# A change to a kernel

A Trainium2 kernel in raw Bass. Each change is traced through the code before it is run; then its result is given, and at the end why.

## The inputs

From the reference program:

~~~python
D_MODEL = 1024
BATCH = 1
SEQ = 256
DEPTH = 1
HGRN_EXPAND = 128
HGRN_WIDTH = D_MODEL
HGRN_HEADS = HGRN_WIDTH // HGRN_EXPAND
HGRN_HEAD_V = HGRN_WIDTH // HGRN_HEADS
HGRN_CHUNK = 16
POOL_WINDOWS = (2, 4, 8, 16)
POOL_GROUPS = len(POOL_WINDOWS)
POOL_WIDTH = D_MODEL
POOL_GROUP_DIM = POOL_WIDTH // POOL_GROUPS
D_FF = 4 * D_MODEL
IN_COLS = 4 * HGRN_WIDTH + POOL_WIDTH + 2 * D_MODEL
DEEPNORM_ALPHA = (2.0 * DEPTH) ** 0.25
DEEPNORM_BETA = (8.0 * DEPTH) ** -0.25
LN_EPS = 1e-5
RMS_EPS = 1e-6
N_MEM = 256
EPS = 1e-6
NEG = -1e30
ROPE_THETA = 10000.0
MOBA_HEADS = 8
MOBA_HD = 64
MOBA_WIDTH = MOBA_HEADS * MOBA_HD
MOBA_BLOCK = 256
MOBA_TOPK = 3
Q_CHUNK = 128
GMLP_GROUPS = 8
GMLP_GD = 64
GMLP_WIDTH = GMLP_GROUPS * GMLP_GD
GMLP_CHUNK = 128
N_BRANCH = 2
IN_COLS_2 = 3 * MOBA_WIDTH + 2 * GMLP_WIDTH + N_BRANCH * D_MODEL
XA_HEADS = 4
XA_HD = 128
XA_WIDTH = XA_HEADS * XA_HD
PEER_HEADS = 8
PEER_NKEYS = 128
PEER_N = PEER_NKEYS * PEER_NKEYS
PEER_DQ = 256
def setup_inputs(seed=0):
    out = dict(first_inputs(seed))
    for name, value in second_inputs(seed + 1).items():
        if name != "x":
            out[name + "_2"] = value
    return out
def setup_inputs(seed=0):
    import zlib
    import numpy as np
    out = dict(_drawn_inputs(seed))
    spreads = {}
    factors = {'lb_logits': 3.216,
     'hgrn_norm_g': 3.805,
     'norm_mix_g_2': 4.353,
     'gmlp_norm_g_2': 6.915,
     'norm_xa_g_2': 8.0,
     'norm_mem_g_2': 8.0,
     'norm_ffn_g_2': 27.84,
     'final_g_2': 31.91}
    for name, (base, spread) in spreads.items():
        noise = np.random.default_rng([zlib.crc32(name.encode()), seed]).standard_normal(out[name].shape)
        drawn = base * np.exp(spread * noise) if base else spread * noise
        out[name] = __import__('jax').numpy.asarray(drawn.astype(out[name].dtype))
    for name, factor in factors.items():
        out[name] = (out[name] * factor).astype(out[name].dtype)
    return out
~~~

## The kernel

This version passes the check below. Parts that the changes do not touch are left out, as marked.

~~~python
from contextlib import ExitStack
import numpy as np
import concourse.bass as bass
import concourse.mybir as mybir
P = 128
T = 256
MT = T // P
D = 1024
DC = D // P
HEADS = 8
CH = 16
NCH = T // CH
# ... lines 13 to 35 left out
BLOCK, RING, GROUPS = {}, {}, {}
# ... lines 37 to 46 left out
def half_end(b, h=1):
    return 2 * b + h + 1
def group_end(stage, j):
    nb, ng = GROUPS[stage]
    if ng < nb:
        return half_end(BLOCK[stage] + (nb // ng) * (j + 1) - 1)
    per = ng // nb
    return half_end(BLOCK[stage] + j // per, 1 if per == 1 else (j % per) * 2 // per)
SPLIT, _k = {}, 0
for _n, _p in [("x", 2), ("pooled", 4), ("o", 4), ("m", 4), ("mem", 4), ("ln1", 4), ("h", 16),
# ... lines 57 to 61 left out
for _n, _k in [("kT", 4), ("sc", 4), ("sx", 4), ("U", 2 * NPAIR - 2), ("osum", 1), ("obc", 4), ("memT", 4), ("ln1T", 4),
# ... lines 63 to 80 left out
        self.eng, self.sem, self.n, self.dyn = eng, sem, 0, 0
# ... lines 82 to 111 left out
def build(nc, weights, vecs, consts, xT, x, mem, rows, gws, gbs, subkeys, experts, out):
    ctx = ExitStack()
    with ctx:
# ... lines 115 to 124 left out
        def unit(name, u, shape, dt=F32, off=0):
            size = int(np.prod(shape[1:])) * 4
            o = BASE + SMALL + u * UB + off
            assert o + size <= BASE + SMALL + 24 * UB
            return nc.alloc_sbuf_tensor_at(name, shape, dt, offset=o)
        def sem(name):
            return ctx.enter_context(nc.semaphore(name))
        con = small("con", [P, NCON])
        vec = small("vec", [P, NVEC])
        def C(n):
            o, k = CON[n]
            return con[:, o:o + k]
        ident, ones = C("ident"), C("ones")
        raw = [unit(f"raw{s}", s, [P, DC, 256]) for s in range(4)]
        w_lo = [unit(f"w_lo{s}", s, [P, DC, 256], F32R) for s in range(4)]
        w_hi = [unit(f"w_hi{s}", 4 + s, [P, DC, 256], F32R) for s in range(4)]
# ... lines 141 to 147 stand in the diff
        KE = unit("KE", 16, [P, HEADS, T])
        G = unit("G", 17, [P, HEADS, T])
        EG = unit("EG", 18, [P, HEADS, T])
        KI = unit("KI", 19, [P, HEADS, T])
        VN = unit("VN", 10, [P, MT, HEADS, P])
        KE2 = unit("KE2", 18, [P, HEADS, T])
        KN = unit("KN", 17, [P, MT, HEADS, P])
        PT = unit("PT", 20, [P, MT, HEADS, P])
        S = unit("S", 21, [P, 2, HEADS, P])
        SD = unit("SD", 15, [P, HEADS, P])
        OG = unit("OG", 22, [P, HEADS, T])
        PV = unit("PV", 23, [P, DC, T])
        sumA = unit("sumA", 12, [P, DC, T + 16])
        sumB = unit("sumB", 12, [P, 6, T + 16], off=8 * (T + 16) * 4)
        GA = unit("GA", 19, [P, DC, T])
        GB = unit("GB", 16, [P, DC, T])
        SQ = unit("SQ", 20, [P, HEADS, MT, P])
        DG = unit("DG", 17, [P, HEADS * MT, P])
        MB = unit("MB", 14, [P, DC, T])
        AM = unit("AM", 18, [P, 4, 2, T])
        MEM = unit("MEM", 21, [P, MT, D])
        XR = unit("XR", 23, [P, MT, D])
        LNR = unit("LNR", 22, [P, 2, D])
        HT = pair("HT", 14, FF // P, 18)
# ... lines 172 to 177 stand in the diff
        GA2 = unit("GA2", 14, [P, DC, T])
        GB2 = unit("GB2", 15, [P, DC, T])
        QR = unit("QR", 16, [P, 2, 2, T])
        KR = unit("KR", 16, [P, 2, 2, T], off=4096)
        V2 = unit("V2", 17, [P, MT, 512])
        GU = unit("GU", 17, [P, 4, T], off=4096)
        GV = unit("GV", 18, [P, MT, 512])
        WS = unit("WS", 18, [P, 8, P], off=4096)
        R1 = unit("R1", 9, [P, 2, T])
        R2 = unit("R2", 9, [P, 2, T], off=2048)
        AS = unit("AS", 19, [P, 4, 384])
        ATT = unit("ATT", 20, [P, 4, 384])
        AT = pair("AT", 22, 4, 22, 4096)
        GM = pair("GM", 16, 4, 16, 4096)
        GR = unit("GR", 20, [P, 512], off=6144)
        BS = unit("BS", 19, [P, 4, P], off=6144)
        ZB = unit("ZB", 21, [P, 2, 2, MT, P])
        MA = unit("MA", 9, [P, DC, T])
# ... lines 196 to 199 left out
        AXo = pair("AXo", 12, 4, 12, 4096)
        H4 = unit("H4", 10, [P, DC, T])
        PQW = {j: unit(f"PQW{j}", u, [P, DC, 256])
               for j, u in ((2, 14), (3, 15), (4, 7), (5, 4), (6, 9), (7, 13))}
        QP = unit("QP", 20, [P, 2, T], off=6144)
# ... lines 205 to 207 left out
        XO_END = half_end(PQ0 - 1)
# ... lines 209 to 212 left out
        for n, u, j in ((10, 3, 0), (19, 0, 1), (35, 14, 2), (52, 15, 3), (69, 7, 4), (86, 4, 5), (99, 9, 6),
                        (103, 13, 7), (104, 10, 7)):
            OPENED[n] = (u, half_end(PQ0 + j))
# ... lines 216 to 225 left out
        R = {u: unit(f"R{u}", u, [P, 2 * D]) for u in sorted(_uses)}
        eq0 = unit("eq0", 17, [P, 2, 16, 16], off=4096)
# ... lines 228 to 250 left out
        eq = unit("eq", 20, [P, 2, 16, 16], off=4096)
# ... lines 252 to 260 left out
        psum = ctx.enter_context(nc.psum_tensor("ps", [P, 8, 512], F32))
        def bank(r):
            return psum[:, r % 2, :]
        def aux(a):
            return psum[:, 2 + a % 2, :]
        TURNED = ("ln1T", "h2T")
        def norm_turn(m, q):
            return ("h3Ta", q) if m == 0 else (("h3Tb", "h3Tc")[q], 0)
# ... lines 269 to 275 stand in the diff
        def wait_query(eng, j, m):
            if m:
                eng.wait_ge(gemm_done, half_end(PQ0 + j))
            else:
                eng.wait_ge(half_done, 5 + j)
            return bank(RING["pq"] + QUERIES.index((j, m)))[:, 0:T]
        raw_ready = [sem(f"raw_ready{s}") for s in range(4)]
        hi_ready, lo_ready = sem("hi_ready"), sem("lo_ready")
        split_hi, split_lo = sem("split_hi"), sem("split_lo")
        first_in, gemm_done = sem("first_in"), sem("gemm_done")
        drained = [sem(f"drained{s}") for s in range(2)]
# ... lines 287 to 297 left out
        intra_done, o_done, sq_done, o_var, o_std = (
            sem("intra_done"), sem("o_done"), sem("sq_done"), sem("o_var"), sem("o_std"))
        diag_ready, o_ready, pooled_ready, m_ready = (
            sem("diag_ready"), sem("o_ready"), sem("pooled_ready"), sem("m_ready"))
        mem_sq, mem_ms, mem_sd, mem_z = sem("mem_sq"), sem("mem_ms"), sem("mem_sd"), sem("mem_z")
        ln_var, ln_std, ln_z, ln_op = sem("ln_var"), sem("ln_std"), sem("ln_z"), sem("ln_op")
        x_res = sem("x_res")
# ... lines 305 to 310 stand in the diff
            sem("gv_sq"), sem("gv_ms"), sem("gv_sd"), sem("gv_n"), sem("ws_masked"), sem("gm_ready"))
        m2_ready = sem("m2_ready")
        half_done, xn_sq, xn_ms, xn_sd, xn_r, xn_gain, xt_second = (
            sem("half_done"), sem("xn_sq"), sem("xn_ms"), sem("xn_sd"), sem("xn_r"), sem("xn_gain"),
            sem("xt_second"))
        top_v, top_e, idx_ready = sem("top_v"), sem("top_e"), sem("idx_ready")
        row_in = {u: sem(f"row_in{u}") for u in R}
# ... lines 318 to 323 left out
        def group(eng, stage, j):
            eng.wait_ge(gemm_done, group_end(stage, j))
            return bank(RING[stage] + j)
        def drain(ins, stage, j):
            ins.then_inc(drained[(RING[stage] + j) % 2], 1)
        def wait_drained(eng, stage, j):
            r = RING[stage] + j
            eng.wait_ge(drained[r % 2], r // 2 + 2)
        def wide(eng, stage, n):
            eng.wait_ge(gemm_done, half_end(BLOCK[stage] + WBLOCKS[stage] * (n // 2 + 1) - 1))
            return psum[:, 4 + n, :]
# ... lines 335 to 341 left out
        def has_lo(eng, name, j):
            eng.wait_ge(split_lo, SPLIT[name] + j + 1)
# ... lines 344 to 360 left out
        def v3(ap, n):
            return ap.rearrange("p (a b) -> p a b", a=n)
        block = ctx.enter_context(nc.Block())
        @block.sync
        def _(sp):
            def load_x(h):
                sp.dma_start(XF[:, 4 * h:4 * h + 4, :], xT[:, 4 * h:4 * h + 4, :]).then_inc(x_in[h], 16)
            def load(b, s, after=None):
                if after is not None:
                    sp.wait_ge(gemm_done, after)
# ... lines 371 to 375 left out
            half = DC // 2 * 256
# ... lines 377 to 386 left out
            with sp.Fori(0, BLOCK["xq"] // 4) as i:
                for s in range(4):
                    load(i * 4 + (4 + s), s, i * 8 + half_end(s))
# ... lines 390 to 392 left out
            load(BLOCK["xq"] + 1, (BLOCK["xq"] + 1) % 4, half_end(BLOCK["wo2"] + 1))
# ... lines 394 to 396 left out
            for j in range(2):
                load(BLOCK["xo"] + j, (BLOCK["xo"] + j) % 4, half_end(BLOCK["wo2"] + 2 + j))
# ... lines 399 to 411 left out
        def _(pe):
            def take(s, ready):
                pe.wait_ge(lo_ready, ready)
                return w_hi[s], w_lo[s]
            def free_bank(r):
                pe.wait_ge(drained[r % 2], r // 2 + 1)
            def parts(w, op):
                return ((w[0], op[1]), (w[1], op[0]), (w[0], op[0]))
            def across(dst, w, op, ks, first=True, last=True, k0=0):
                for c in range(2):
                    for i in ks:
                        for n, (a, b) in enumerate(parts(w, op)):
                            mm = pe.matmul(dst[:, c * T:(c + 1) * T], a[:, i, c * P:(c + 1) * P],
# ... lines 425 to 427 left out
                                           skip_group_check=True)
                return mm
            def down(dst, w, op, ks, first=True, last=True, k0=0):
                for m in range(MT):
                    for i in ks:
                        for n, (a, b) in enumerate(parts(w, op)):
                            mm = pe.matmul(dst[:, m * 256:(m + 1) * 256],
# ... lines 435 to 437 left out
                                           skip_group_check=True)
                return mm
            def halves_of(kind, dst, s, op, ready, need=None, first=True, last=True, k0=0, mid=None):
                for h in range(2):
                    if mid and h == 1:
                        mid()
                    w = take(s, ready + h)
                    if need:
                        has_lo(pe, *need[h])
                    kind(dst, w, op, range(4 * h, 4 * h + 4), first and h == 0, last and h == 1, k0
                         ).then_inc(gemm_done, 1)
            def one(stage, j, op, kind, need=None, mid=None):
                r, b = RING[stage] + j, BLOCK[stage] + j
                free_bank(r)
                halves_of(kind, bank(r), b % 4, op, half_end(b, 0), need, mid=mid)
            def query(j, m, hs=(0, 1)):
# ... lines 454 to 456 left out
                for h in hs:
# ... lines 458 to 467 left out
                    if m:
                        mm.then_inc(gemm_done, 1)
# ... lines 470 to 481 left out
            def wide_groups(stage, op, name=None, mid=None):
                for g in range(2):
                    if mid and g == 1:
                        mid()
                    for k in range(WBLOCKS[stage]):
                        b = BLOCK[stage] + WBLOCKS[stage] * g + k
                        for h in range(2):
# ... lines 489 to 491 left out
                            for m in range(MT):
                                for i in (2 * h, 2 * h + 1):
                                    for n, (a, o) in enumerate(parts(w, op)):
                                        mm = pe.matmul(
# ... lines 496 to 499 left out
                                            skip_group_check=True)
                            mm.then_inc(gemm_done, 1)
            def first_of(name):
                return ((name, 1), (name, 3))
            def halves(stage, j, op, kind, need=None):
                b = BLOCK[stage] + j
                for h in range(2):
# ... lines 507 to 511 left out
                    kind(bank(r), w, op, range(4 * h, 4 * h + 4), k0=-4 * h).then_inc(gemm_done, 1)
# ... lines 513 to 555 left out
            def intra(q):
# ... lines 557 to 559 left out
                for h in range(4 * q, 4 * q + 4):
                    dst = psum[:, 4 + h // 2, (h % 2) * T:(h % 2 + 1) * T]
                    for m in range(MT):
                        mm = pe.matmul(dst[:, m * P:(m + 1) * P], VN[:, m, h, :], PT[:, m, h, :],
                                       start=(h % 2 == 0 and m == 0), stop=True,
                                       skip_group_check=True)
                mm.then_inc(intra_done, 1)
            def before(c):
# ... lines 568 to 571 left out
                for h in range(HEADS):
                    t0 = (h % 2) * T + c * PAIR
                    mm = pe.matmul(psum[:, 4 + h // 2, t0:t0 + PAIR], S[:, c % 2, h, :],
                                   Q[:, h, c * PAIR:(c + 1) * PAIR], start=False, stop=True,
                                   skip_group_check=True)
# ... lines 577 to 586 left out
            one("pv", 0, opA, across)
            ke_turn(0)
            ke_turn(1)
            one("pv", 1, opA, across)
            ke_turn(2)
            ke_turn(3)
            one("pv", 2, opA, across)
            scores(0)
            scores(1)
            one("pv", 3, opA, across)
            scores(2)
            scores(3)
            one("og", 0, opA, across)
            cross(0)
            cross(1)
            one("og", 1, opA, across)
            cross(2)
            cross(3)
            one("og", 2, opA, across)
# ... lines 606 to 608 left out
            for n in range(1, NPAIR):
                st, j = [("og", 3), ("ga", 0), ("ga", 1), ("ga", 2), ("ga", 3), ("gb", 0),
                         ("gb", 1)][n - 1]
                one(st, j, opA, across, mid=lambda: before(n))
                if n < NPAIR - 1:
                    adds(n)
            one("gb", 2, opA, across)
# ... lines 616 to 623 left out
            one("gb", 3, opA, across, mid=lambda: head_sums(1).then_inc(aux_done, 1))
            def pool_groups(h):
                b = BLOCK["pool"]
                w = take(b % 4, half_end(b, h))
                for g in (2 * h, 2 * h + 1):
                    has_lo(pe, "pooled", g)
                    r = RING["pool"] + g
                    free_bank(r)
                    mm = across(bank(r), w, opB, range(2 * g, 2 * g + 2))
                mm.then_inc(gemm_done, 1)
# ... lines 634 to 644 left out
            one("wa", 0, opC, across, first_of("o"))
            for j in range(1, 4):
                one("wa", j, opC, across)
# ... lines 648 to 650 left out
            def memory_rest():
                to_across("memT", MEM, 2)
                to_across("memT", MEM, 3)
            wide_groups("wo", opA, "m", memory_rest)
            has_lo(pe, "mem", 3)
            one("xka", 0, opB, across)
            pe.wait_ge(ln_z, 1)
# ... lines 658 to 671 stand in the diff
            def turn_mixed():
                pe.wait_ge(rms_z, 2)
                for j in range(4):
                    to_across("h2T", XN, j)
            one("xkb", 0, opB, across, mid=turn_mixed)
            one("q2", 0, opC, across, first_of("h2"))
            one("q2", 1, opC, across)
            for j in range(2):
                one("k2", j, opC, across)
            for j in range(2):
                one("v2", j, opC, down)
            def att_scores(a):
# ... lines 684 to 687 left out
                for part in range(2):
                    for h in range(4):
                        rw = slice(32 * h, 32 * h + 32)
                        dst = psum[:, 4 + h, :]
                        mm = pe.matmul(dst[:, 0:P], QR[rw, a, part, 0:P], KR[rw, a, part, 0:P],
                                       start=(part == 0), stop=(part == 1), skip_group_check=True)
                        mm = pe.matmul(dst[:, P:3 * P], QR[rw, a, part, P:T], KR[rw, a, part, :],
                                       start=False, stop=(part == 1), skip_group_check=True)
                mm.then_inc(quad_done, 1)
            def att_turn(a):
                pe.wait_ge(att_p, a + 1)
                for h in range(4):
                    for n in range(3):
                        mm = pe.transpose(psum[:, 4 + h, n * P:(n + 1) * P],
                                          AS[:, h, n * P:(n + 1) * P], ident)
                mm.then_inc(quad_done, 1)
            def att_values(a):
# ... lines 705 to 708 left out
                for h in range(4):
# ... lines 710 to 712 left out
                    pe.matmul(o, V2[:, 0, vs], ATT[:, h, 0:T], start=True, stop=False,
                              skip_group_check=True)
                    mm = pe.matmul(o[:, P:T], V2[:, 1, vs], ATT[:, h, T:3 * P], start=False,
                                   stop=True, skip_group_check=True)
                mm.then_inc(aux_done, 1)
            def spatial(n):
                dst = free_aux("z", n)
                for c in range(2):
                    for m in range(MT):
                        for half in range(2):
                            g = 2 * (2 * n + c) + half
                            mm = pe.matmul(dst[64 * half:64 * half + 64,
                                               (c * MT + m) * P:(c * MT + m + 1) * P],
                                           GV[:, m, g * 64:(g + 1) * 64], WS[:, g, :],
                                           start=True, stop=True, skip_group_check=True)
                mm.then_inc(aux_done, 1)
            att_scores(0)
            for j in range(2):
                one("gu", j, opC, across)
            att_turn(0)
            one("gv", 0, opC, down)
            att_scores(1)
            one("gv", 1, opC, down)
            att_values(0)
            one("ga2", 0, opC, across)
            one("ga2", 1, opC, across)
            att_turn(1)
            one("ga2", 2, opC, across)
            att_values(1)
            one("ga2", 3, opC, across)
            one("gb2", 0, opC, across)
            one("gb2", 1, opC, across)
# ... lines 745 to 748 left out
            one("gb2", 2, opC, across)
            one("gb2", 3, opC, across)
            for j in range(2):
                halves("ma", j, AT, across, "at")
            for j in range(2):
                halves("gm", j, GM, across, "gm")
            def side_half(stage, op, g, m, k, h):
                nk = WBLOCKS[stage]
                b = BLOCK[stage] + nk * g + k
                w = take(b % 4, half_end(b, h))
                for i in (2 * h, 2 * h + 1):
                    for n, (a, o) in enumerate(parts(w, op)):
                        mm = pe.matmul(psum[:, 4 + 2 * m + g, :], o[:, 4 * k + i, m * P:(m + 1) * P],
# ... lines 762 to 764 left out
                                       skip_group_check=True)
                if m:
                    mm.then_inc(gemm_done, 1)
# ... lines 768 to 773 left out
            def both_sides(stage, op, name):
                nk = WBLOCKS[stage]
                for k in range(nk):
                    b = BLOCK[stage] + k
                    for h in range(2):
                        w = take(b % 4, half_end(b, h))
                        has_lo(pe, name, 2 * k + h)
                        for m in range(MT):
                            for i in (2 * h, 2 * h + 1):
                                for n, (a, o) in enumerate(parts(w, op)):
                                    mm = pe.matmul(psum[:, 4 + 2 * m, :], o[:, 4 * k + i, m * P:(m + 1) * P],
# ... lines 785 to 787 left out
                                                   skip_group_check=True)
                        mm.then_inc(gemm_done, 1)
# ... lines 790 to 796 left out
            def cross_query(m, pieces):
                r = RING["xq"] + m
                for k, h in pieces:
# ... lines 800 to 810 left out
                    if m:
                        mm.then_inc(gemm_done, 1)
# ... lines 813 to 889 left out
            def sums(it, g):
                m = it // 8
                pe.wait_ge(dg_ready, 8 * it + g + 1)
                for k in range(*PICKS[it][g]):
                    rows_ = wait_row(pe, it, k)
                    for n in range(2):
                        mm = pe.matmul(psum[:, 4 + 2 * m + n, :], DIAG[:, k, :],
                                       rows_[:, D + n * 512:D + (n + 1) * 512],
                                       start=(it % 8 == 0 and k == 0), stop=True,
                                       skip_group_check=True)
# ... lines 900 to 932 left out
        def _(act):
            st = Steps(act, act_step)
            def upper(s, in_at, first=False, halves_=(0, 1)):
                for h in halves_:
                    if h or not first:
                        act.wait_ge(raw_ready[s], in_at)
                    else:
                        act.wait_ge(first_in, 16)
                    act.activation(w_hi[s][:, 4 * h:4 * h + 4, :], raw[s][:, 4 * h:4 * h + 4, :],
                                   ACT.Copy).then_inc(hi_ready, 1)
# ... lines 943 to 950 left out
            def evac(stage, j, dst, func, further=True):
                pb = group(act, stage, j)
                drain(act.activation(dst, v3(pb, 2), func), stage, j)
                if further:
                    ahead(BLOCK[stage] + j + 3)
            def hi_of(j, src, op):
                act.activation(two(op, j)[0], src, ACT.Copy).then_inc(split_hi, 1)
            def hi_turned(name, j, op, gain=None):
                pa = batch(act, name, j)
                if gain is None:
                    return act.activation(two(op, j)[0], v3(pa, 2), ACT.Copy).then_inc(split_hi, 1)
                for c in (2 * j, 2 * j + 1):
                    g = vec[:, VEC[gain] + c:VEC[gain] + c + 1]
                    src = pa[:, (c % 2) * T:(c % 2 + 1) * T]
                    ins = act.activation(op[0][:, c, :], src, ACT.Copy, scale=g)
# ... lines 966 to 986 left out
            for j in range(4):
                evac("pv", j, PV[:, 2 * j:2 * j + 2, :], ACT.Copy)
                for n in (2 * j, 2 * j + 1) if j < 2 else ():
                    pa = batch(act, "kT", n)
                    drain_aux(act.activation(KN[:, n // 2, 4 * (n % 2):4 * (n % 2) + 4, :], v3(pa, 4),
                                             ACT.Copy), "kT", n)
            def after_chunks():
                act.wait_ge(o_done, 1)
                act.activation(SQ[:, :, :, :].rearrange("p h m t -> p (h m t)"),
                               psum[:, 4:8, :].rearrange("p a b -> p (a b)"), ACT.Square
                               ).then_inc(sq_done, 1)
                act.dma_start(MEM[:, :, :], mem.rearrange("(m p) d -> p m d", p=P)).then_inc(mem_in, 16)
                for g in range(4):
                    act.wait_ge(pooled_ready, g + 1)
                    hi_of(g, PV[:, 2 * g:2 * g + 2, :], opB)
            for st_, dst in (("og", OG), ("ga", GA), ("gb", GB)):
# ... lines 1003 to 1005 left out
                for j in range(4):
# ... lines 1007 to 1009 left out
                    if (st_, j) == ("gb", 2):
                        act.wait_ge(o_var, 1)
                        act.activation(st16[:, :], st16[:, :], ACT.Sqrt).then_inc(o_std, 1)
                        has_lo(act, "pooled", 3)
# ... lines 1014 to 1020 left out
            for j in range(4):
                act.wait_ge(o_ready, j + 1)
                hi_of(j, OG[:, 2 * j:2 * j + 2, :], opC)
            ahead(31)
            st.sync()
            act.activation(mrs[:, :], msq[:, :], ACT.Copy).then_inc(mem_sq, 1)
# ... lines 1027 to 1029 left out
            for j in range(4):
                ahead(31 + j)
                act.wait_ge(m_ready, j + 1)
                hi_of(j, AM[:, j], opA)
            for j in range(4):
                hi_turned("memT", j, opB, "memg")
# ... lines 1036 to 1040 left out
            evac("xka", 0, KX[:, 0:2, :], ACT.Copy, further=False)
            for j in range(4):
                act.wait_ge(ln_op, j + 1)
                hi_of(j, LT[:, j % 2], opC)
                if j == 1:
                    ahead(BLOCK["up"] + 2)
            r0, b0 = RING["up"], BLOCK["up"]
# ... lines 1048 to 1061 stand in the diff
            act.dma_start(LNR[:, :, :], rows[2:4, :].partition_broadcast(P)).then_inc(rows_in, 16)
            ahead(BLOCK["xkb"])
            act.wait_ge(ln_var, 2)
            act.activation(rst[:, :], rst[:, :], ACT.Sqrt).then_inc(ln_std, 1)
            def warm(func):
                st.then(act.activation(lbd[:, 2:3], C("zero"), func))
            def root(n):
                act.wait_ge(rms_ms, n)
                act.activation(rst[:, :], rst[:, :], ACT.Sqrt).then_inc(rms_sd, 1)
            def scaled(n):
                act.wait_ge(rms_rst, n)
                act.activation(XN[:, 1, :], XR[:, 1, :], ACT.Copy, scale=rst[:, 1:2]).then_inc(rms_z, 1)
            act.wait_ge(gemm_done, half_end(BLOCK["down"] + 15))
# ... lines 1075 to 1088 left out
            for j in range(2):
                evac("xv", j, VX[:, :, 256 * j:256 * j + 256], ACT.Copy, further=False)
            for j in range(4):
                hi_turned("h2T", j, opC, "mixg")
                if j == 1:
                    ahead(BLOCK["q2"] + 1)
            evac("xkb", 0, KX[:, 2:4, :], ACT.Copy, further=False)
            ahead(BLOCK["q2"] + 2)
            ahead(BLOCK["v2"] + 1)
            for j in range(2):
                evac("v2", j, V2[:, :, 256 * j:256 * j + 256], ACT.Copy)
# ... lines 1100 to 1110 left out
            def turned(a, n, src, dst):
                act.wait_ge(quad_done, n)
                act.activation(dst, src, ACT.Copy).then_inc(att_t, 1)
# ... lines 1114 to 1117 left out
            turned(0, 2, psum[:, 4:8, 0:384], ATT[:, :, :])
# ... lines 1119 to 1133 left out
            turned(1, 4, psum[:, 4:8, 0:384], ATT[:, :, :])
            for j in range(2, 4):
                evac("ga2", j, GA2[:, 2 * j:2 * j + 2, :], ACT.Sigmoid)
            hi_of(1, v3(batch(act, "pv1"), 2), AT)
# ... lines 1138 to 1144 left out
            for j in range(4):
                act.wait_ge(m2_ready, j + 1)
                hi_of(j, AM[:, j], opC)
                if j:
                    ahead(BLOCK["wo2"] + j - 1)
                else:
                    act.wait_ge(gemm_done, half_end(BLOCK["ma"] + 1))
                    act.dma_start(LNR[:, :, :], rows[5:7, :].partition_broadcast(P)).then_inc(rows2_in, 16)
            ahead(BLOCK["wo2"] + 3)
            act.wait_ge(gemm_done, half_end(BLOCK["gm"] + 1))
# ... lines 1155 to 1168 left out
            def hi_side(m, q):
                act.activation(opB[0][:, 4 * q:4 * q + 4, m * P:(m + 1) * P],
                               v3(batch(act, *norm_turn(m, q)), 4), ACT.Copy).then_inc(split_hi, 1)
            def cross_rows(m):
                if m:
                    act.wait_ge(gemm_done, half_end(xq + 1))
# ... lines 1175 to 1177 left out
                drain(act.activation(QN[:, m, :], bank(RING["xq"] + m), ACT.Copy, scale=rst[:, m:m + 1]),
                      "xq", m)
            def cross_across(m):
                name = ("qTa", "qTb")[m]
                drain_aux(act.activation(QX[:, :, m * P:(m + 1) * P], v3(batch(act, name), 4), ACT.Copy), name)
# ... lines 1183 to 1192 left out
            def cross_turned(m, n):
                act.wait_ge(quad_done, 7 + 4 * m + n)
                act.activation(XT[:, 2 * n:2 * n + 2, :, m * P:(m + 1) * P],
                               psum[:, 4 + 2 * m + n, :].rearrange("p (h s t) -> p h s t", h=2, s=2),
                               ACT.Copy).then_inc(xt_second if n else att_t, 1)
            def values_hi(m):
                act.activation(AXo[0][:, :, m * P:(m + 1) * P], v3(batch(act, ("xpva", "xpvb")[m]), 4),
                               ACT.Copy).then_inc(split_hi, 1)
            def rows_across(name, m):
                drain_aux(act.activation(H4[:, 0:4, m * P:(m + 1) * P], v3(batch(act, name, 0), 4),
# ... lines 1203 to 1241 left out
            def head_scores(j, m):
                name = scores_of(j, m)
                act.wait_ge(xn_r, 3 + m)
                drain_aux(act.activation(SC[:, m, 2 * j:2 * j + 2, :], v3(batch(act, *name)[:, 0:T], 2),
# ... lines 1246 to 1263 left out
            def queries(j, m):
                drain(act.activation(QP[:, :, m * P:(m + 1) * P], v3(wait_query(act, j, m), 2), ACT.Copy),
# ... lines 1266 to 1333 left out
            act.activation(YO[:, 1, 512:D], XN[:, 1, 512:D], ACT.Copy, scale=rst[:, 1:2]).then_inc(fin_z, 1)
        @block.vector
        def _(dve):
            st = Steps(dve, dve_step)
            for s in range(2):
                dve.engine_nop().then_inc(drained[s], 1)
# ... lines 1340 to 1362 left out
            def low_half(w, ready, h):
                ks = slice(4 * h, 4 * h + 4)
                dve.wait_ge(hi_ready, ready)
                dve.tensor_tensor(w_lo[w][:, ks, :], raw[w][:, ks, :], w_hi[w][:, ks, :],
                                  ALU.subtract).then_inc(lo_ready, 1)
# ... lines 1368 to 1373 left out
            for h in range(2):
                ks = slice(4 * h, 4 * h + 4)
                dve.wait_ge(x_in[h], 16)
                dve.tensor_copy(opA[0][:, ks, :], XF[:, ks, :]).then_inc(split_hi, 1)
# ... lines 1378 to 1557 left out
                st.do(dve.scalar_tensor_tensor(out=MB[:, 2 * j, :], in0=pb[:, 0:T], scalar=V("ps", 2 * j),
                                               in1=GB[:, 2 * j, :], op0=ALU.mult, op1=ALU.mult))
                drain(dve.scalar_tensor_tensor(out=MB[:, 2 * j + 1, :], in0=pb[:, T:], scalar=V("ps", 2 * j + 1),
                                               in1=GB[:, 2 * j + 1, :], op0=ALU.mult, op1=ALU.mult),
                      "pool", j)
# ... lines 1563 to 1580 left out
            for j in range(2, 4):
                lo_of(j, OG[:, 2 * j:2 * j + 2, :], opC, "o")
# ... lines 1583 to 1585 left out
            dve.tensor_scalar(mrs[:, :], mrs[:, :], 1.0 / D, RMS_EPS, ALU.mult, ALU.add
# ... lines 1587 to 1593 left out
            for j in range(4):
                pb = group(dve, "wa", j)
                drain(dve.tensor_tensor(AM[:, j], v3(pb, 2), GA[:, 2 * j:2 * j + 2, :], ALU.mult),
                      "wa", j)
                wait_drained(dve, "wa", j)
                dve.tensor_tensor(AM[:, j], AM[:, j], MB[:, 2 * j:2 * j + 2, :], ALU.add
                                  ).then_inc(m_ready, 1)
                lo_of(j, AM[:, j], opA, "m")
                if j < 3:
                    ahead_low(32 + j)
            lo_turned("mem", "memT", 0, opB, "memg")
            ahead_low(35)
            lo_turned("mem", "memT", 1, opB, "memg")
            ahead_low(36)
            def norm(stage, n):
                for j in range(4):
                    if stage == "wo" and j == 2:
                        lo_turned("mem", "memT", 2, opB, "memg")
                        lo_turned("mem", "memT", 3, opB, "memg")
# ... lines 1613 to 1617 left out
                    dve.scalar_tensor_tensor(out=xs, in0=xs, scalar=ALPHA, in1=wide(dve, stage, j),
                                             op0=ALU.mult, op1=ALU.add).then_inc(wide_drained, 1)
# ... lines 1620 to 1625 left out
                dve.tensor_scalar(rst[:, :], mv[:, :, 1], LN_EPS, None, ALU.add).then_inc(ln_var, 1)
# ... lines 1627 to 1634 left out
                if stage == "down":
                    for m in range(MT):
                        dve.scalar_tensor_tensor(
                            out=XR[:, m, :], in0=XR[:, m, :], scalar=rst[:, m:m + 1], in1=LNR[:, 1, :],
                            op0=ALU.mult, op1=ALU.add).then_inc(x_new, 1)
# ... lines 1640 to 1647 left out
            def gain_and_bias(done):
                for m in range(MT):
                    st.then(dve.tensor_tensor(XR[:, m, :], XR[:, m, :], LNR[:, 0, :], ALU.mult))
                    dve.tensor_tensor(XR[:, m, :], XR[:, m, :], LNR[:, 1, :], ALU.add
# ... lines 1652 to 1654 left out
            for j in range(4):
                pa = batch(dve, "ln1T", j)
                if j >= 2:
                    has_lo(dve, "ln1", j - 2)
                for c in (2 * j, 2 * j + 1):
                    ins = dve.tensor_scalar(LT[:, j % 2, c % 2, :], pa[:, (c % 2) * T:(c % 2 + 1) * T],
                                            V("ln1g", c), V("ln1b", c), ALU.mult, ALU.add)
                    if c % 2 == 0:
                        st.do(ins)
                drain_aux(ins, "ln1T", j)
                wait_aux(dve, "ln1T", j)
                dve.engine_nop().then_inc(ln_op, 1)
                if j % 2:
                    lo_of(j - 1, LT[:, 0], opC, "ln1")
                    lo_of(j, LT[:, 1], opC, "ln1")
            ahead_low(BLOCK["up"] + 2)
# ... lines 1671 to 1684 stand in the diff
            ahead_low(BLOCK["down"] + 5)
            dve.wait_ge(x_res, 2)
            norm("down", 2)
            def rms(n):
                dve.wait_ge(rms_sq, n)
                if n > 1:
                    st.then(dve.tensor_reduce(rst[:, :], ssq[:, :, 0:2], AX, ALU.add))
                dve.tensor_scalar(rst[:, :], ssq[:, :, 0] if n == 1 else rst[:, :], 1.0 / D, RMS_EPS,
                                  ALU.mult, ALU.add).then_inc(rms_ms, 1)
# ... lines 1694 to 1704 left out
            rms_across(1, "h2T", "mixg", opC)
# ... lines 1706 to 1708 left out
            for stage, dst in (("q2", QR), ("k2", KR)):
                for j in range(2):
                    ahead_low(BLOCK[stage] + j + 2)
                    pb = group(dve, stage, j)
                    st.do(dve.tensor_tensor(R1[:, :, :], v3(pb, 2), cos, ALU.mult))
                    st.then(dve.tensor_tensor(R2[:, :, :], v3(pb, 2), sin, ALU.mult))
                    st.do(dve.tensor_tensor(dst[:, j, 0, :], R1[:, 0, :], R2[:, 1, :], ALU.subtract))
                    drain(dve.tensor_tensor(dst[:, j, 1, :], R1[:, 1, :], R2[:, 0, :], ALU.add), stage, j)
                    wait_drained(dve, stage, j)
            def att_softmax(a):
                dve.wait_ge(quad_done, 2 * a + 1)
                st.then(dve.scalar_tensor_tensor(
                    out=AS[:, :, :], in0=psum[:, 4:8, 0:384], scalar=float(MHD) ** -0.5,
                    in1=C("amask").rearrange("p (a b) -> p a b", a=1).broadcast_to([P, 4, 384]),
                    op0=ALU.mult, op1=ALU.add))
# ... lines 1724 to 1749 left out
            def att_out(a):
                pa = batch(dve, f"pv{a}")
                drain_aux(lower(a, v3(pa, 2), AT, "at"), f"pv{a}")
# ... lines 1753 to 1755 left out
            dve.tensor_scalar(ssq[:, :, 2], ssq[:, :, 1], 1.0 / 512, RMS_EPS, ALU.mult, ALU.add
# ... lines 1757 to 1766 left out
            for n in range(2):
# ... lines 1768 to 1770 left out
                for m in range(MT):
                    ins = dve.tensor_tensor(
                        ZB[:, n, :, m, :], pa.rearrange("p (c m t) -> p c m t", c=2, m=MT)[:, :, m, :],
                        bs, ALU.add)
# ... lines 1775 to 1783 left out
            for j in range(4):
# ... lines 1785 to 1787 left out
                drain(dve.tensor_tensor(MA[:, 2 * j:2 * j + 2, :], v3(pb, 2),
                                        GA2[:, 2 * j:2 * j + 2, :], ALU.mult), "ma", j)
            wait_stage(dve, "ma", 4)
            for j in range(4):
                pb = group(dve, "gm", j)
                drain(dve.tensor_tensor(AM[:, j], v3(pb, 2), GB2[:, 2 * j:2 * j + 2, :], ALU.mult),
# ... lines 1794 to 1803 left out
            def residual_side(stage, n, m, g):
                if stage == "wo2" and g == 0:
                    dve.wait_ge(gemm_done, half_end(BLOCK["wo2"] + 1))
                elif m:
                    dve.wait_ge(gemm_done, half_end(BLOCK["wo2"] + 3 if stage == "wo2" else BLOCK["xo"] + g))
# ... lines 1809 to 1811 left out
                dve.tensor_tensor(xs, xs, psum[:, 4 + 2 * m + g, :], ALU.add).then_inc(wide_drained, 1)
# ... lines 1813 to 1823 left out
            def lo_side(m, q):
# ... lines 1825 to 1828 left out
                drain_aux(dve.tensor_tensor(opB[1][sl], v3(pa, 4), opB[0][sl], ALU.subtract), *norm_turn(m, q))
# ... lines 1830 to 1848 left out
            def values_lo(m):
# ... lines 1850 to 1853 left out
                drain_aux(dve.tensor_tensor(AXo[1][:, :, ts], v3(pa, 4), AXo[0][:, :, ts], ALU.subtract), name)
                lo_drained("ax", name, 0)
            def rows_across(name, m):
                drain_aux(dve.tensor_copy(H4[:, 4:8, m * P:(m + 1) * P], v3(batch(dve, name, 1), 4)), name, 1)
# ... lines 1858 to 1951 left out
            def index(it, ks):
                dve.scalar_tensor_tensor(out=IDX[:, it, ks], in0=ef[:, 0, ks], scalar=float(NK), in1=ef[:, 1, ks],
                                         op0=ALU.mult, op1=ALU.add).then_inc(idx_ready, 1)
# ... lines 1955 to 2068 left out
            for g in range(8):
                dot_rows(14, g)
                if g == 1:
                    dve.wait_ge(fin_sq, 1)
                    dve.tensor_scalar(rst[:, 0:1], ssq[:, 0, 0:1], RMS_EPS, None, ALU.add).then_inc(fin_ms, 1)
# ... lines 2074 to 2088 left out
            halves_ = (slice(0, 512), slice(512, D))
# ... lines 2090 to 2093 left out
            for cs in halves_:
                dve.scalar_tensor_tensor(out=XR[:, 1, cs], in0=R[UNIT_OF[255]][:, D + cs.start:D + cs.stop],
                                         scalar=coef[:, 1, 15:16], in1=XR[:, 1, cs],
                                         op0=ALU.mult, op1=ALU.add).then_inc(fin_x, 1)
# ... lines 2098 to 2110 left out
        def _(pool):
# ... lines 2112 to 2114 left out
            def free_slot(n):
# ... lines 2116 to 2119 left out
                elif OPENED[n][1] is not None:
                    pool.wait_ge(gemm_done, OPENED[n][1])
# ... lines 2122 to 2206 left out
~~~

## The check

Each version is built for the chip and then run in the instruction-level simulator with its race detector on. The run must end, and the outputs must be finite and agree with the reference within bounds. A version can fail by a data race, a semaphore race, a deadlock, NaN or inf, wrong values, a read of memory that it has not written, or a refusal by the build. The simulator fills memory that was never written with NaN and refuses most reads of bytes that still belong to an earlier tile.

## Change 1, to the kernel above

~~~diff
--- before.py
+++ after.py
@@ -141,7 +141,9 @@
         def pair(name, u, chunks, u2=None, off2=0):
             return (unit(name + "_hi", u, [P, chunks, T], F32R),
                     unit(name + "_lo", u + 1 if u2 is None else u2, [P, chunks, T], F32R, off=off2))
-        opA, opB, opC = pair("opA", 8, DC), pair("opB", 10, DC), pair("opC", 12, DC)
+        opA, opB = pair("opA", 8, DC), pair("opB", 10, DC)
+        both_C = unit("both_C", 12, [P, 2, DC, T], F32R)
+        opC = both_C[:, 0, :, :], both_C[:, 1, :, :]
         XF = unit("XF", 14, [P, DC, T])
         Q = unit("Q", 14, [P, HEADS, T])
         FK = unit("FK", 15, [P, HEADS, T])
@@ -172,6 +174,7 @@
         RL = unit("RL", 9, [P, 2, 2, T])
         RQ = unit("RQ", 9, [P, 2, 2, T], off=4096)
         LT = unit("LT", 21, [P, 2, 2, T])
+        US = unit("US", 21, [P, 2, 2, T], off=4096)
         KX = unit("KX", 8, [P, XH, T])
         VX = unit("VX", 8, [P, MT, XH * XHD], off=4096)
         XN = unit("XN", 21, [P, MT, D])
@@ -269,7 +272,11 @@
         def aux_bank(name, j):
             if name == "h4Ta":
                 return psum[:, 4 + j, :]
+            if name == "ln1T" and j >= 2:
+                return psum[:, 4 + j, :]
             return psum[:, 2 + j, :] if name in TURNED and j >= 2 else aux(AUX[name] + j)
+        def up_banks(s):
+            return psum[:, 4 + 2 * (s % 2):6 + 2 * (s % 2), :]
         def scores_of(j, m):
             i = QUERIES.index((j, m))
             return ("psa", 0) if i == 0 else ("psb", i - 1) if i < 3 else ("psc", i - 3)
@@ -305,6 +312,7 @@
         rms_sq, rms_ms, rms_sd, rms_z, rms_rst = (
             sem("rms_sq"), sem("rms_ms"), sem("rms_sd"), sem("rms_z"), sem("rms_rst"))
         x_new = sem("x_new")
+        up_copied, up_summed = sem("up_copied"), sem("up_summed")
         quad_done, quad_read = sem("quad_done"), sem("quad_read")
         att_max, att_exp, att_p, att_t = sem("att_max"), sem("att_exp"), sem("att_p"), sem("att_t")
         gv_sq, gv_ms, gv_sd, gv_n, ws_masked, gm_ready = (
@@ -658,14 +666,26 @@
             for j in range(4):
                 to_across("ln1T", XR, j)
             b0, r0 = BLOCK["up"], RING["up"]
-            one("up", 0, opC, across, first_of("ln1"))
-            for j in range(1, 4):
-                one("up", j, opC, across)
+            def up_block(s, ready, need=None):
+                dst = up_banks(s)
+                for h in range(2):
+                    w_up, w_down = take((b0 + s) % 4, ready + h)
+                    if need:
+                        has_lo(pe, *need[h])
+                    for c in range(2):
+                        for k in range(4 * h, 4 * h + 4):
+                            pe.matmul(dst[:, c, :], w_up[:, k, c * P:(c + 1) * P], both_C[:, :, k, :],
+                                      start=(k == 0), stop=False, skip_group_check=True)
+                            mm = pe.matmul(dst[:, c, 0:T], w_down[:, k, c * P:(c + 1) * P], both_C[:, 0, k, :],
+                                           start=False, stop=(k == 7), skip_group_check=True)
+                    mm.then_inc(gemm_done, 1)
+            for s in range(4):
+                free_bank(r0 + s)
+                up_block(s, half_end(b0 + s, 0), first_of("ln1") if s == 0 else None)
             with pe.Fori(1, 4) as i:
                 for s in range(4):
-                    b, r = b0 + s, r0 + s
-                    pe.wait_ge(drained[r % 2], i * 2 + (r // 2 + 1))
-                    halves_of(across, bank(r), b % 4, opC, i * 8 + half_end(b, 0))
+                    pe.wait_ge(drained[(r0 + s) % 2], i * 2 + ((r0 + s) // 2 + 1))
+                    up_block(s, i * 8 + half_end(b0 + s, 0))
             wide_groups("down", HT, "h")
             for j in range(2):
                 one("xv", j, opB, down)
@@ -1048,14 +1068,17 @@
             with act.Fori(0, 4) as i:
                 for s in range(4):
                     act.wait_ge(gemm_done, i * 8 + half_end(b0 + s))
+                    act.activation(US[:, s % 2], up_banks(s)[:, :, 0:T], ACT.Copy).then_inc(up_copied, 1)
+                    b = b0 + s + 3
+                    upper(b % 4, i * 16 + 16 * (b // 4 + 1), halves_=(0,))
+                    act.wait_ge(up_summed, i * 4 + (s + 1))
                     act.wait_ge(split_lo, i * 4 + (SPLIT["h"] + s - 1))
-                    act.activation(RL[:, s % 2], v3(bank(r0 + s), 2), ACT.Relu
+                    act.activation(RL[:, s % 2], US[:, s % 2], ACT.Relu
                                    ).then_inc(drained[(r0 + s) % 2], 1)
                     act.wait_ge(drained[(r0 + s) % 2], i * 2 + ((r0 + s) // 2 + 2))
                     act.activation(HT[0][:, bass.ds(i * 8 + 2 * s, 2), :], RL[:, s % 2], ACT.Square
                                    ).then_inc(split_hi, 1)
-                    b = b0 + s + 3
-                    upper(b % 4, i * 16 + 16 * (b // 4 + 1))
+                    upper(b % 4, i * 16 + 16 * (b // 4 + 1), halves_=(1,))
             split_to[0] += 16
             ahead(BLOCK["down"] + 4)
             act.wait_ge(x_res, 2)
@@ -1671,14 +1694,17 @@
             with st.loop(0, 4, 4) as i:
                 for s in range(4):
                     b = BLOCK["up"] + s + 3
-                    for h in range(2):
-                        low_half(b % 4, i * 8 + half_end(b, h), h)
+                    dve.wait_ge(up_copied, i * 4 + (s + 1))
+                    dve.tensor_tensor(US[:, s % 2], US[:, s % 2], up_banks(s)[:, :, T:], ALU.add
+                                      ).then_inc(up_summed, 1)
+                    low_half(b % 4, i * 8 + half_end(b, 0), 0)
                     dve.wait_ge(split_hi, i * 4 + (SPLIT["h"] + s + 1))
                     dve.wait_ge(split_lo, i * 4 + (SPLIT["h"] + s))
                     st.then(dve.tensor_tensor(RQ[:, s % 2], RL[:, s % 2], RL[:, s % 2], ALU.mult))
                     cs = bass.ds(i * 8 + 2 * s, 2)
                     dve.tensor_tensor(HT[1][:, cs, :], RQ[:, s % 2], HT[0][:, cs, :], ALU.subtract
                                       ).then_inc(split_lo, 1)
+                    low_half(b % 4, i * 8 + half_end(b, 1), 1)
             low_to[0] += 16
             dve.wait_ge(rows_in, 16)
             gain_and_bias(x_res)
~~~

### Trace

1. Hunks in order.
   - opC becomes two slices of `both_C`, [P,2,DC,T] F32R at unit 12.
   - New `US`, [P,2,2,T] at unit 21, offset 4096.
   - `aux_bank` sends ln1T j=2,3 to banks 6,7 (before: 4,5); `up_banks(s)` is banks 4,5 for even s and 6,7 for odd s.
   - New semaphores `up_copied` and `up_summed`.
   - PE: `up_block` replaces `one`/`halves_of` for the up stage.
   - ACT: copies columns 0:T into US, splits `upper` in two, waits `up_summed`, then Relu from US.
   - DVE: adds columns T: into US and reorders the two `low_half` calls.

2. both_C. One [P,DC,T] fp32 buffer is 8*256*4 = 8192 bytes. HT's 32 chunks of 1024 bytes fill four units (14 to 17, then 18 to 21), which fits 8192-byte units. both_C therefore spans units 12 and 13, exactly where opC_hi and opC_lo lay. `op[0][:, c, :]` now slices an access pattern instead of a tensor; the shape is unchanged.

3. US. It holds bytes 4096 to 8191 of unit 21, which are also HT_lo chunks 28 to 31, MEM's upper half and XN row 1. Could HT_lo writes destroy live US data? Chunks 28,29 are written at trip i=3, s=2, and chunks 30,31 at s=3. US[:,0] is chunks 28,29 and US[:,1] is chunks 30,31. At s=2 the DVE waits `split_hi, i * 4 + (SPLIT["h"] + s + 1)`, posted by the Square, which itself waited on `drained` from the Relu that reads US[:,0]. US[:,0] is dead by then and is not used again; s=3 is the same with US[:,1]. MEM's transposes precede the up blocks on PE, and the first US copy waits on `gemm_done` of block 0. XN comes after down. The overlay holds.

4. Matmul arithmetic. `take` returns w_hi, w_lo. The first matmul streams both_C[:, :, k, :], 2*256 = 512 columns: hi*hi into 0:T and hi*lo into T:. The second adds lo*hi into 0:T. These are the same three products as `parts`. The output is 512 fp32, one whole bank, within the one-bank rule the Trainium skill states under "PSUM — Partial Sum Buffer". `start=(k == 0)` clears only that c's own bank. Columns T: never see stop=True, but `skip_group_check=True` is given, and `att_values` likewise leaves columns 0:P without a stop. Values are right.

5. ln1T. j=2,3 go to banks 6,7. The previous users are the wo sums, read by norm before `ln_var`, hence before `ln_z`. Does up s=1 overwrite them too early? Block 0's second half waits `has_lo` on ("ln1",3), which follows the DVE reads of both batches. Block 0 itself uses 4,5. Closed.

6. ACT/DVE handshake. Trip 0, s=0: copy → up_copied 1; DVE add → up_summed 1; Relu waits 1. Middle, i=2, s=1: both wait 10. Last: 16. US[:, s%2] is rewritten two steps later, after ACT has waited on that Relu's `drained`. The DVE add has one PSUM input. ACT posts hi h0 before it waits for the sum, and the DVE posts the sum before low_half h0; ACT posts hi h1 after Square, and the DVE needs it only after the HT_lo write. There is no cycle. hi_ready order stays h0, h1 per block, so counts 2b+1 and 2b+2 hold.

7. Reuse of banks 4 to 7 within up. Number the steps t=0..15. Step t writes the banks of t-2. Step 2 waits `drained[r%2] >= r//2+1`, which is the Relu of step 0, after its sum. Step 15 waits for step 13's Relu, and 13 used banks 6,7. Each up step is covered.

8. After step 15 comes `wide_groups("down", HT, "h")`. Which banks? `wide` returns `psum[:, 4 + n, :]`, with group n//2 and thus row tile n%2. Group 0 uses banks 4,5. Their last up user is step 14 (i=3, s=2). Before this change up lived in banks 0,1, so this handover did not exist. Is step 14's reading over before the first down matmul? Its readers are ACT's copy of 0:T and the DVE's add of T:.

9. Test by printed waits. The last drained wait on PE is step 15's, covering step 13 only; step 14's drain would be the next of the other parity, and no printed line on PE waits for it. Down's first block is up+16. Its weight halves are made by the DVE at step t=13 (b = up+t+3). There the order is add 13, low_half h0, HT_lo 13, low_half h1. So the `lo_ready` values 2b+1 and 2b+2 of down block 0 are both posted before the DVE's add 14. ACT's upper for that block is likewise in step 13, before copy 14.

10. Could `has_lo` on "h" close it? "h" has 16 pieces and down has 8 blocks per group (the ACT wait `BLOCK["down"] + 15` gives 16 in all), so piece 2k+h matches chunks 4k+2h; block 0 needs pieces 0 and 1, written at trips 0 and 1. That does not reach step 14. Lines 489 to 491 of `wide_groups` are left out; the sibling `both_sides` shows take and has_lo(2k+h) in that place. Block 1 of down would be ordered, since its low_half h0 comes after add 14, but block 0 has already started banks 4 and 5 with a clearing matmul.

11. Size of the gap. PE runs step 15, 32 matmuls, after step 13's Relu, while ACT does Square 13, half a split and copy 14, then the DVE adds. The readers may usually finish in time, but that is time, not order. The engines are independent streams, and the PSUM page says the hardware does not arbitrate a TensorE write against a reader of the same bank and quadrant: it must be guarded by semaphore per bank. Banks 6,7 of step 15 against down group 1 are safe: group 1 needs later weights, made after the loop.

12. Forecast. Arithmetic, overlays, counts and the handshake hold. The weak place is the first down block writing banks 4 and 5 with no printed wait on the step 14 copy and add. That is an unordered PSUM write against reads from two engines, so the race detector is expected to report it. The remaining doubt is what the left-out lines of `wide_groups` wait for.

Verdict before the run: it fails with a data race (chance of passing: 24 in 100).

### Result

The version failed with a data race.

~~~text
PsumBankConflict: PSUM bank conflict (core 0): PE WRITE(ps) and the earlier DVE READ(ps) both use PSUM bank 4, partitions 0-31, and nothing orders them: the earlier instruction is DVE instruction #369 and engine PE is only synchronized with DVE instructions through #365.
Prior Instruction I-8407 : DVE TensorTensor wait:S[up_copied]>=R[DVE_tmp_8404] out=[dt.float32@US_99_set:[[1024, 128], [1, 512]]] in=[dt.float32@US_99_set:[[1024, 128], [1, 512]], dt.float32@ps_set+2304:[[4096, 128], [512, 2], [1, 256]]] op=AluOpType.add  update:S[up_summed]++1
Current Instruction I-2640 :  PE Matmult wait:S[split_lo]>=23 out=[dt.float32@ps_set+2048:[[4096, 128], [1, 512]]] in=[dt.float32r@w_hi2_61_set:[[2048, 128], [1, 512]], dt.float32r@HT_lo_95_set:[[8192, 128], [1, 128]]] start_tensor_calc=True stop_tensor_calc=False tile_size=(128, 128) tile_position=(0, 0) 
~~~

## Trying a fix

Steps 8 to 10 found this: PE's down matmul opens bank 4 while DVE #369, the step 14 sum, is unordered; PE knows only #365, and `split_lo` 23 is merely piece 0. PE needs `up_summed` at 16, which covers both last sums and, through `up_copied`, ACT's copies.

~~~diff
--- before.py
+++ after.py
@@ -687,4 +687,5 @@
                     pe.wait_ge(drained[(r0 + s) % 2], i * 2 + ((r0 + s) // 2 + 1))
                     up_block(s, i * 8 + half_end(b0 + s, 0))
+            pe.wait_ge(up_summed, 16)
             wide_groups("down", HT, "h")
             for j in range(2):
~~~

The DVE posts `up_summed` once in each of 4 times 4 steps, so 16 is the final count, and each sum follows ACT's copy. Banks 4 to 7 are then read out before down writes them. The last sums need only up matmuls and weight blocks loaded behind them, so no cycle appears. What remains is a fault past this point that the first run never reached, in the left-out lines or the US overlay. Chance of passing: 88 in 100.

The patched version passed the check.

The run confirms that the unordered read is gone and that the wait ends; it was not run on a chip. The cure orders more than needed. The step 14 sum is count 15, which covers banks 4 and 5. Count 16 also holds down's group 0 behind step 15's copy and sum of banks 6 and 7, and gives up that overlap. By step 11, group 1's later weights already ordered those banks.

## Why change 1 failed

Two engines' accesses to one PSUM bank and quadrant must be ordered. The rule is in the message and on the Trainium skill's page "PSUM — Partial Sum Buffer": hardware does not arbitrate, an overlap on the chip raises `PSUM_COLLISION`, and the colliding read mostly gets wrong data. Before the change, up used banks 0 and 1 through `bank(r)`, so down's accumulators shared none of them.

The trace in hindsight. The forecast was right. Steps 8 and 9 decided it: banks 4 and 5 pass from step 14 to down with no `drained` wait for 14.

Step 10 is false in "written at trips 0 and 1": pieces 0 and 1 are written at steps 0 and 1, both in trip i=0. Its conclusion stands. Step 9 goes too far in "no printed line on PE waits for it": the `free_bank` calls in `one("xv", j, opB, down)` wait on `drained` again, with ring numbers that are left out. They stand after `wide_groups("down", HT, "h")`, so they cannot order down's first write.

Step 10 guessed the left-out lines 489 to 491 from `both_sides`; the message's `split_lo` count fits `has_lo` on piece 0, and the conflict shows that nothing in them ordered the first down matmul behind the sum.

The trace also blamed ACT's copy 14. The message names only the DVE add, so that pair is likely but was not shown on its own. The patched version covers it, since each sum waits for `up_copied`.

To carry over. When a stage's accumulators move to PSUM banks that the next stage writes, check that its first write to each bank is ordered after the last accesses that another engine made to that bank in the same quadrants, by a wait of its own or through other waits. Here PE's `drained` waits in the up loop reach only step 13, so they cover neither step 14's reads of banks 4 and 5 nor step 15's reads of banks 6 and 7; only the second pair was ordered by other waits.
